# A change to a kernel

A Trainium2 kernel in raw Bass. Each change is traced through the code before it is run; then its result is given, and at the end why.

## The inputs

From the reference program:

~~~python
D_MODEL = 1024
BATCH = 1
SEQ = 512
DEPTH = 2
CTX_LEN = 256
GRID_W = 64
N_EVEN = (DEPTH + 1) // 2
N_ODD = DEPTH // 2
N_MOD = 6
EPS = 1e-6
MIX_WIDTH = D_MODEL
FOURIER_WIDTH = MIX_WIDTH // 2
FOURIER_GROUPS = 4
FOURIER_GROUP_DIM = FOURIER_WIDTH // FOURIER_GROUPS
GLA_HEADS = 4
GLA_VAL_WIDTH = MIX_WIDTH - FOURIER_WIDTH
GLA_DV = GLA_VAL_WIDTH // GLA_HEADS
GLA_DK = GLA_DV // 2
GLA_KEY_WIDTH = GLA_HEADS * GLA_DK
GLA_GATE_RANK = 16
GLA_GATE_TEMP = 16.0
GLA_CHUNK = 64
EVEN_SPLITS = [FOURIER_WIDTH,
               FOURIER_WIDTH + GLA_KEY_WIDTH,
               FOURIER_WIDTH + 2 * GLA_KEY_WIDTH,
               FOURIER_WIDTH + 2 * GLA_KEY_WIDTH + GLA_VAL_WIDTH,
               FOURIER_WIDTH + 2 * GLA_KEY_WIDTH + 2 * GLA_VAL_WIDTH]
EVEN_IN_WIDTH = EVEN_SPLITS[-1] + GLA_GATE_RANK
HEAD_DIM = 128
ATT_HEADS = D_MODEL // HEAD_DIM
ATT_KV_HEADS = 2
ATT_GROUP = ATT_HEADS // ATT_KV_HEADS
Q_WIDTH = ATT_HEADS * HEAD_DIM
Q_BLOCK = 128
CONV_W = 3
def setup_inputs(seed=0):
    out = dict(first_inputs(seed))
    for name, value in second_inputs(seed + 1).items():
        if name != "x":
            out[name + "_2"] = value
    return out
def setup_inputs(seed=0):
    import zlib
    import numpy as np
    out = dict(_drawn_inputs(seed))
    spreads = {}
    factors = {'g_gla_out': 2.735,
     'g_q': 7.678,
     'g_k': 8.0,
     'rw_lnx_g_2': 3.693,
     'rw_lnx_b_2': 5.011,
     'hg_lb_logits_2': 2.741,
     'hg_norm_g_2': 3.788}
    for name, (base, spread) in spreads.items():
        noise = np.random.default_rng([zlib.crc32(name.encode()), seed]).standard_normal(out[name].shape)
        drawn = base * np.exp(spread * noise) if base else spread * noise
        out[name] = jnp.asarray(drawn.astype(out[name].dtype))
    for name, factor in factors.items():
        out[name] = (out[name] * factor).astype(out[name].dtype)
    return out
~~~

## The kernel

This version passes the check below. Parts that the changes do not touch are left out, as marked.

~~~python
from contextlib import ExitStack
from math import exp
import concourse.bass as bass
from concourse import mybir
F32 = mybir.dt.float32
I32 = mybir.dt.int32
# ... lines 7 to 13 stand in the diff
LAT, CTX = 512, 256
T = LAT + CTX
TT = T // P
N_MOD = 6
MT = N_MOD * KD
# ... lines 19 to 24 stand in the diff
ROUTE_SCALE = 2.5
COLS = [
    ("bmod", 3 * MT), ("gmix", 2 * KD), ("gffn", 2 * KD), ("gfin", KD), ("g1_2", KD), ("g2_2", KD), ("gfin_2", KD),
    ("c", 4 * KD), ("bgate", 2 * 2), ("ggla", 4), ("gqk", 10),
    ("fcw", 2 * 3 * 2 * KF), ("fcb", 2 * 2 * KF),
    ("rwconv", 9 * 12), ("w0", 8), ("a0", 8), ("k_k", 4), ("k_a", 4), ("r_k", 4), ("lnx_g", 4), ("lnx_b", 4),
    ("lb", 2 * 2 * 4), ("hgn", 1),
]
COL = {}
_at = 0
for _name, _n in COLS:
    COL[_name] = _at
    _at += _n
# ... lines 38 to 40 left out
for _name, _n in [("cols", NCOL), ("mod", 3 * 2 * MT), ("gsc", 6 * 2 * KD), ("ident", P), ("ones", P), ("bones", P),
                  ("rw_masks", T), ("rst64", T), ("misc", 32), ("X", KD * T), ("A", KD * T), ("W", 2 * KF * P),
# ... lines 43 to 50 left out
def stage(nc, name, names, early=None):
    st = ExitStack()
    sems = {n: nc.alloc_semaphore(f"{name}_{n}") for n in names.split()}
    sems.update(early or {})
    st.callback(nc.all_engine_barrier)
    st.callback(lambda: nc.clear_and_free_semaphores(list(sems.values())))
    return st, sems
# ... lines 58 to 69 left out
def kernel_program(nc, io):
    top = ExitStack()
    with top:
        ar = top.enter_context(nc.sbuf_tensor("arena", [P, ARENA], F32))
        ps = top.enter_context(nc.psum_tensor("psum", [P, 8, 512], F32))
# ... lines 75 to 85 left out
        m["cols"] = at(OFF["cols"], NCOL)
# ... lines 87 to 91 left out
        m["misc"] = at(OFF["misc"], 32)
        m["X"], m["A"] = at(OFF["X"], KD, T), at(OFF["A"], KD, T)
# ... lines 94 to 119 left out
        project(nc, m, "dn1", down, H, [LAT] * KD, residual(m, LAT, 1, 5), squares=LAT, then=rwp,
                also=lambda sp: load_ctx(sp, m, io, ctx), gain=COL["gfin"], ctx=ctx)
# ... lines 122 to 127 left out
        hgrn_in(nc, m, hgp, Norm(m, T, 4, (2, 0), kept=True))
# ... lines 129 to 131 left out
        early = {n: nc.alloc_semaphore("rou_" + n) for n in ("w", "wsg", "wsd")}
# ... lines 133 to 140 left out
class Mods:
    def __init__(self, m, io, passes, slots, banks):
# ... lines 143 to 145 left out
        self.SEMS = " mdm mdr mdt mde mdg " + " ".join(f"mdw{u}" for u in range(self.R)) + " "
# ... lines 147 to 179 left out
    def add(self, dve, s, u):
        m, n = self.m, self.passes[u]
        l, t = n // MOD_PASSES, n % MOD_PASSES
        cols, mod = m["cols"], m["mod"]
# ... lines 184 to 186 left out
        for v in range(2):
            dve.tensor_tensor(mod[:, l, v, t * 16:(t + 1) * 16].rearrange("p (j c) -> p j c", j=4), turned[:, v, :, :],
                              cols[:, b:b + 16].rearrange("p (j c) -> p j c", j=4), ADD).then_inc(s["mde"], 1)
        if t != 1:
# ... lines 191 to 193 left out
            for v in range(2):
                dve.scalar_tensor_tensor(m["gsc"][:, 2 * l + t // 2, v * KD:(v + 1) * KD], mod[:, l, v, k * KD:(k + 1) * KD],
                                         1.0, cols[:, g:g + KD], ADD, MUL).then_inc(s["mdg"], 1)
# ... lines 197 to 203 left out
def first_modulations(nc, m, io, then):
    mods = Mods(m, io, [0], [BIG + u * MOD_PASS for u in range(KD)], [0])
    st, s = stage(nc, "mod", "const x zero sc own sq ss" + mods.SEMS)
    cols, X = m["cols"], m["X"]
    silu_c = m["at"](OFF["silu"], 2, KD, 32)
    ss, sq = m["at"](NRM_SS, T), m["at"](NRM_SQ, 2, T)
    with st, nc.Block() as block:
        @block.sync
        def _(sp):
            sp.dma_start(cols, io["cols"]).then_inc(s["const"], 16)
            mods.begin(sp, s)
            then.begin(m, sp)
        @block.gpsimd
        def _(pool):
            pool.dma_start(X, io["xT"].rearrange("(k p) n -> p k n", p=P)).then_inc(s["x"], 16)
            for name in ("ident", "ones", "bones", "rw_masks", "rst64"):
                pool.dma_start(m[name], io[name]).then_inc(s["x"], 16)
            pool.wait_ge(s["x"], 16 * 6)
        @block.scalar
        def _(act):
            act.wait_ge(s["const"], 16)
            act.wait_ge(s["zero"], 1)
            cv = cols[:, COL["c"]:COL["c"] + 4 * KD].rearrange("p (g v k) -> p g k v", g=2, v=2)
            act.activation(silu_c[:, 0, :, 0:2], cv[:, 0, :, :], ACT.Silu)
            act.activation(silu_c[:, 1, :, 0:2], cv[:, 1, :, :], ACT.Silu).then_inc(s["sc"], 1)
            act.wait_ge(s["x"], 16 * 6)
            for k in range(KD):
                if k >= 3:
                    act.wait_ge(s["ss"], k - 2)
                act.activation(ss if k == 0 else sq[:, k % 2, :], X[:, k, :], ACT.Square).then_inc(s["sq"], 1)
            mods.rows(act, s, 0)
        @block.tensor
        def _(pe):
            pe.wait_ge(s["sc"], 1)
            for i in range(KD):
                mods.step(pe, s, i)
            pe.wait_ge(s["x"], 16 * 6)
            mods.turn(pe, s, 0)
        @block.vector
        def _(dve):
            dve.memset(silu_c, 0.0).then_inc(s["zero"], 1)
            own = Count(dve, s["own"])
            own.done(dve.memset(m["misc"][:, 0:1], EPS))
            own.done(dve.memset(m["misc"][:, 1:2], GN_EPS))
            own.done(dve.memset(m["misc"][:, 2:3], 0.0))
            own.done(dve.memset(m["misc"][:, 3:4], 1.0))
            own.done(dve.memset(m["misc"][:, 4:5], EPS * EPS))
            for k in range(1, KD):
                dve.wait_ge(s["sq"], k + 1)
                if k >= 2:
                    dve.wait_ge(s["ss"], k - 1)
                dve.tensor_tensor(ss, ss, sq[:, k % 2, :], ADD).then_inc(s["ss"], 1)
            dve.wait_ge(s["const"], 16)
            mods.add(dve, s, 0)
# ... lines 258 to 261 left out
NRM_KEPT = OFF["silu"]
# ... lines 263 to 296 left out
class Pairs:
    KH = KD // 2
    RAW = (OFF["W"], OFF["W"] + KF * P)
    SUMS = {1: OFF["W"] + KF * P + 4 * KH * P, 2: OFF["W"] + 4 * KH * P}
    SEMS = "mm ws tb t4 c1 c2 c7 c11 c12 c21 c22 "
# ... lines 302 to 333 left out
    def sums(self, pool, m, s, p):
# ... lines 335 to 341 left out
        pool.tensor_tensor(s2, s1, a11, SUB).then_inc(s["ws"], 1)
        pool.tensor_tensor(a21, a11, a21, SUB).then_inc(s["ws"], 1)
    def last_sum(self, pool, m, s, p):
# ... lines 345 to 347 left out
        pool.tensor_tensor(a12, a12, self.piece(m, p, 5), SUB).then_inc(s["ws"], 1)
class Halves:
    def __init__(self, m, src, kh, n, t2, t3, t4):
        self.src, self.kh, self.h = src, kh, n // 2
        self.T = {x: m["at"](o, kh, n // 2) for x, o in ((2, t2), (3, t3), (4, t4))}
# ... lines 353 to 357 left out
    def sums(self, dve, s):
        t1, t2, b22 = self.block(0, 1), self.T[2], self.block(1, 1)
        dve.tensor_tensor(t1, t1, self.block(0, 0), SUB).then_inc(s["tb"], 1)
        dve.wait_ge(s["tb"], 1)
        dve.tensor_tensor(t2, b22, t1, SUB).then_inc(s["tb"], 1)
        dve.wait_ge(s["tb"], 2)
        dve.tensor_tensor(self.T[3], t2, self.block(0, 0), SUB).then_inc(s["tb"], 1)
    def behind_norm(self, dve, s):
        t1, t2, b22 = self.block(0, 1), self.T[2], self.block(1, 1)
        dve.wait_ge(s["na"], 4)
        dve.tensor_tensor(t1, t1, self.block(0, 0), SUB).then_inc(s["tb"], 1)
        dve.wait_ge(s["tb"], 1)
        dve.wait_ge(s["na"], 6)
        dve.tensor_tensor(t2[:, 0:2, :], b22[:, 0:2, :], t1[:, 0:2, :], SUB)
        dve.wait_ge(s["na"], 8)
        dve.tensor_tensor(t2[:, 2:4, :], b22[:, 2:4, :], t1[:, 2:4, :], SUB).then_inc(s["tb"], 1)
        dve.wait_ge(s["tb"], 2)
        dve.tensor_tensor(self.T[3], t2, self.block(0, 0), SUB).then_inc(s["tb"], 1)
    def last_sum(self, pool, s):
# ... lines 377 to 383 stand in the diff
        self.root = m["at"](NRM_KEPT if kept else NRM_SQ, T)[:, 0:n]
    def pe(self, pe, s):
        if not self.kept:
# ... lines 387 to 394 stand in the diff
        for k in range(KD):
            act.wait_ge(s["nxn"], k + 1)
            for j, a, b in [(0, 0, LAT)] + ([(1, LAT, T)] if self.n == T else []):
                o = act.activation(m["A"][:, k, a:b], self.xn[:, k % 2, a:b], ACT.Identity,
                                   scale=m["gsc"][:, self.gsc, KD + k:KD + k + 1] if j else latent[:, k:k + 1],
                                   bias=m["mod"][:, self.shift[0], j, self.shift[1] * KD + k:self.shift[1] * KD + k + 1])
# ... lines 401 to 413 stand in the diff
        self.gain = m["cols"][:, gain:gain + KD]
        self.logs, self.root, self.apart = at(BIG + 28 * T, T + LAT), at(BIG + 30 * T, T), at(BIG + 31 * T, LAT)
        self.plain, self.first, self.both = at(NRM_RT, LAT), at(NRM_RT, LAT), m["misc"][:, 8:8 + KD]
    def pe(self, pe, s):
        wide_sums(pe, self.m, s, T)
        pe.matmul(self.m["ps"][:, 5, :], self.m["ones"], self.plain, start=True, stop=True).then_inc(s["nbc"], 1)
    def act(self, act, s):
        m, ps, misc, logs = self.m, self.m["ps"], self.m["misc"], self.logs
        act.activation(misc[:, 30:31], misc[:, 3:4], ACT.Ln)
        act.wait_ge(s["nbc"], 1)
        act.activation(logs[:, 0:LAT], ps[:, 6, :], ACT.Ln, scale=1.0 / D, bias=misc[:, 4:5])
        act.activation(logs[:, LAT:T], ps[:, 7, 0:CTX], ACT.Ln, scale=1.0 / D, bias=misc[:, 0:1])
        act.wait_ge(s["nbc"], 2)
        act.activation(logs[:, T:T + LAT], ps[:, 5, :], ACT.Ln, scale=1.0 / D, bias=misc[:, 0:1]).then_inc(s["nlg"], 1)
        act.wait_ge(s["nlg"], 1)
        act.activation(self.root, logs[:, 0:T], ACT.Exp, scale=-0.5).then_inc(s["nrs"], 1)
        act.activation(self.first, logs[:, T:T + LAT], ACT.Exp, scale=-0.5).then_inc(s["nrs"], 1)
        act.wait_ge(s["ngg"], 1)
        self.modulate(act, s, self.both)
        kept = m["at"](NRM_KEPT, T)
        act.activation(kept[:, LAT:T], logs[:, LAT:T], ACT.Exp, scale=-0.5)
        act.wait_ge(s["ndl"], 1)
# ... lines 436 to 442 stand in the diff
        x = self.m["X"][:, k, 0:LAT]
        dve.scalar_tensor_tensor(x, x, self.gain[:, k:k + 1], self.first, MUL, MUL)
def wide_sums(pe, m, s, n):
    ss = m["at"](NRM_SS, T)
    mm = pe.matmul(m["ps"][:, 6, :], m["ones"], ss[:, 0:LAT], start=True, stop=True)
# ... lines 448 to 459 stand in the diff
    engines = [evac(t)[0] for t in range(N)]
    sq, ss = m["at"](NRM_SQ, 2, T), m["at"](NRM_SS, T)
    kinds = [(ss, sq)] if gain is None else [(m["at"](NRM_RT, LAT), sq), (ss, m["at"](NRM_XN, 2, T))]
    S = len(kinds)
    with st, nc.Block() as block:
        @block.sync
        def _(sp):
            feed.rest(m, sp, s["mm"])
            if also is not None:
                also(sp)
            if then is not None:
                then.behind(m, sp, feed, s["mm"])
        @block.tensor
        def _(pe):
            if norm is not None:
                norm.pe(pe, s)
            for t in range(N):
# ... lines 477 to 480 left out
                if norm is not None and t == 3:
                    pe.wait_ge(s["nxn"], KD)
                for k in range(kt):
                    if norm is not None and t == 0:
                        pe.wait_ge(s["na"], k + 1)
# ... lines 486 to 491 left out
        def _(act):
            if norm is not None:
                norm.act(act, s)
            for t in range(N):
                if engines[t] == "act":
                    act.wait_ge(s["mm"], t + 1)
                    evac(t)[1](act, s, t % 4).then_inc(s["act"], 1)
                if squares is not None:
                    act.wait_ge(s["dve"], t + 1)
                    if t >= 3:
                        act.wait_ge(s["ss"], S * (t - 2))
                    for j, (total, one) in enumerate(kinds):
                        out = total[:, 0:squares] if t == 0 else one[:, t % 2, 0:squares]
                        scale = m["cols"][:, gain + t:gain + t + 1] if j else 1.0
                        act.activation(out, m["X"][:, t, 0:squares], ACT.Square, scale=scale).then_inc(s["sq"], 1)
        @block.gpsimd
        def _(pool):
            if ctx is not None:
                pool.wait_ge(s["ctx"], 16)
                X = m["X"]
                c, q = ss[:, LAT:T], sq[:, 0, LAT:T]
                pool.tensor_tensor(c, X[:, 0, LAT:T], X[:, 0, LAT:T], MUL).then_inc(s["cs"], 1)
                for k in range(1, KD):
                    if k > 1:
                        pool.wait_ge(s["cs"], k)
                    pool.tensor_tensor(q, X[:, k, LAT:T], X[:, k, LAT:T], MUL).then_inc(s["cx"], 1)
                    pool.wait_ge(s["cx"], k)
                    pool.wait_ge(s["cs"], k)
                    pool.tensor_tensor(c, c, q, ADD).then_inc(s["cs"], 1)
        @block.vector
        def _(dve):
            if norm is not None:
                norm.dve(dve, s)
            def add(t):
# ... lines 526 to 531 left out
            for t in range(N):
# ... lines 533 to 535 left out
                if squares is not None and t >= 2:
                    add(t - 1)
            if squares is not None:
                add(N - 1)
            if gain is not None:
                dve.wait_ge(s["ss"], S * (N - 1))
                dve.scalar_tensor_tensor(ss[:, 0:LAT], kinds[0][0], EPS, ss[:, 0:LAT], MUL, ADD)
def pair_bank(ps, q, x, h):
    return ps[:, 3 * (q % 2) + {1: 0, 6: 0, 5: 0, 3: 0, 2: 1, 7: 2, 4: 2}[x], 0:h]
def join(nc, m, name, feed, b, n, layer, which, parts, then=None, also=None, gain=None, ctx=None):
    st, s = stage(nc, name, Pairs.SEMS + "own sq ss cx cs", {**feed.sems, **(ctx or {})})
    ps, X, h, N, KH = m["ps"], m["X"], n // 2, feed.n, feed.KH
    sq, ss = m["at"](NRM_SQ, 2, T), m["at"](NRM_SS, T)
    kinds = [(ss, sq)] if gain is None else [(m["at"](NRM_RT, LAT), sq), (ss, m["at"](NRM_XN, 2, T))]
# ... lines 550 to 554 left out
    with st, nc.Block() as block:
        @block.sync
        def _(sp):
            feed.rest(m, sp, s)
            if also is not None:
                also(sp, s)
            if then is not None:
                sp.wait_ge(s["ws"], 4 * N)
                then.behind(m, sp, feed, s["mm"])
# ... lines 564 to 597 left out
        def _(pool):
# ... lines 599 to 604 left out
            if ctx is not None:
                pool.wait_ge(s["ctx"], 16)
                c, one = ss[:, LAT:T], sq[:, 0, LAT:T]
                pool.tensor_tensor(c, X[:, 0, LAT:T], X[:, 0, LAT:T], MUL).then_inc(s["cs"], 1)
                for k in range(1, KD):
                    if k > 1:
                        pool.wait_ge(s["cs"], k)
                    pool.tensor_tensor(one, X[:, k, LAT:T], X[:, k, LAT:T], MUL).then_inc(s["cx"], 1)
# ... lines 613 to 616 left out
        def _(act):
            def square(j):
# ... lines 619 to 624 left out
                for i, (total, one) in enumerate(kinds):
                    out = total[:, 0:n] if j == 0 else one[:, j % 2, 0:n]
                    scale = m["cols"][:, gain + tiles[j]:gain + tiles[j] + 1] if i else 1.0
                    act.activation(out, X[:, tiles[j], 0:n], ACT.Square, scale=scale).then_inc(s["sq"], 1)
# ... lines 629 to 645 left out
        def _(dve):
# ... lines 647 to 650 left out
            def add(j):
# ... lines 652 to 690 left out
def pair_banks(ps, b, n):
    return ps[:, 2 * b:2 * b + 2, :].rearrange("p a c -> p (a c)")[:, 0:n]
# ... lines 693 to 703 left out
                ins = dve.scalar_tensor_tensor(x, m["ps"][:, 2 * b + j, 0:e - a], g, x, MUL, ADD)
# ... lines 705 to 707 left out
def ffn_up(nc, m, layer, n, feed, norm, then, mods):
    st, s = stage(nc, f"up{layer}", Norm.SEMS + Pairs.SEMS + "cg cv tg tv own sl hv" + mods.SEMS, feed.sems)
    ps, cols, at = m["ps"], m["cols"], m["at"]
# ... lines 711 to 722 left out
    with st, nc.Block() as block:
        @block.sync
        def _(sp):
            mods.begin(sp, s)
            for q in range(KF):
                sp.wait_ge(s["mm"], feed.made[q, 3])
                if q + 2 < KF:
                    feed.load(m, sp, q + 2)
                for i in (2 * q, 2 * q + 1):
                    if mods.R <= i < mods.N:
                        mods.load(sp, s, i)
                if q == KF - 3:
                    break
            sp.wait_ge(s["ws"], 4 * KF)
            then.behind(m, sp, feed, s["mm"])
        @block.tensor
        def _(pe):
# ... lines 740 to 777 left out
            for j, x in enumerate((1, 2)):
                for k in range(4):
                    pe.wait_ge(s["na"], 4 * j + k + 1)
# ... lines 781 to 794 left out
        def _(pool):
            feed.sums(pool, m, s, 0)
            b.last_sum(pool, s)
            feed.last_sum(pool, m, s, 0)
            for q in range(1, KF):
                feed.sums(pool, m, s, q)
                feed.last_sum(pool, m, s, q)
        @block.scalar
        def _(act):
# ... lines 804 to 810 left out
            for q in range(KF):
# ... lines 812 to 829 left out
                act.activation(H[:, q, 0:n], U[:, 0, 0:n], ACT.Identity, scale=column(q, 0, 1), bias=column(q, 0, None)
# ... lines 831 to 835 left out
                act.activation(value[:, 0:n], U[:, 1, 0:n], ACT.Identity, scale=column(q, 1, 1), bias=column(q, 1, None)
# ... lines 837 to 839 left out
        def _(dve):
# ... lines 841 to 861 left out
            for q in range(KF):
# ... lines 863 to 874 left out
                if q >= 2 and u and k == 0 and u <= len(mods.passes):
                    mods.add(dve, s, u - 1)
                dve.wait_ge(s["cg"], q + 1)
                taps(q, 0, U[:, 0, :], H[:, q, :], "tg")
                dve.wait_ge(s["cv"], q + 1)
                taps(q, 1, U[:, 1, :], value, "tv")
            gated(KF - 1)
def norm_only(nc, m, name, norm):
    st, s = stage(nc, name, Norm.SEMS)
    with st, nc.Block() as block:
        @block.tensor
        def _(pe):
            norm.pe(pe, s)
        @block.scalar
        def _(act):
            norm.act(act, s)
        @block.vector
# ... lines 892 to 898 stand in the diff
        def _(sp):
            for k in range(KD):
                sp.wait_ge(s["x"], k + 1)
                sp.dma_start(io["out"][k * P:(k + 1) * P, :], X[:, k, 0:LAT]).then_inc(s["y"], 16)
            sp.wait_ge(s["y"], 16 * KD)
# ... lines 904 to 917 stand in the diff
EV_U = BIG
EV_Q = BIG + 4 * T
EV_K = BIG + 6 * T
EV_R = BIG + 8 * T
EV_V = BIG + 12 * T
EV_Z = BIG + 16 * T
EV_CUM = EV_Z + T
EV_Q_HAT = EV_CUM + 4 * T
EV_VT = EV_Q_HAT + 4 * T
EV_G = EV_VT + 4 * T
EV_WG = OFF["W"] + 5 * KD * P
GL_STEP = NRM_RT + 8
GL_REF = GL_STEP + 4 * (T // 64)
# ... lines 931 to 941 left out
def even_in(nc, m, io, feed, norm, early, mods):
    st, s = stage(nc, "evi", Norm.SEMS + "wg mm act ab gm ex ln ls cu mid ep en vt vtc own g gp" + mods.SEMS, {**feed.sems})
    ps, at, cols = m["ps"], m["at"], m["cols"]
# ... lines 945 to 955 left out
    def bias(n):
        return cols[:, COL["bgate"] + n:COL["bgate"] + n + 1]
    def chunks(n):
        return cum[:, n, :].rearrange("p (a c) -> p a c", c=RW_C)
    with st, nc.Block() as block:
        @block.sync
        def _(sp):
            sp.dma_start(wg[0:16, :, :], io["w_gla_gate"].rearrange("d r n -> r d n")).then_inc(s["wg"], 16)
            mods.begin(sp, s)
            feed.rest(m, sp, s["mm"], lambda w: mods.between(sp, s, 0, w))
            sp.dma_start(at(GL_DFT, 2 * P), io["dft128"]).then_inc(early["dft"], 16)
            for name, dst in fourier_tables(m).items():
                n = dst.shape[1] * dst.shape[2]
                lo = {"cos_lat": 0, "sin_lat": 4 * LAT, "cos_ctx": 8 * LAT, "sin_ctx": 8 * LAT + 2 * CTX}[name]
                if lo < feed.slots * KD * P:
                    sp.wait_ge(s["mm"], feed.last_over(lo, lo + n))
                if lo + n > feed.slots * KD * P:
                    sp.wait_ge(s["mdm"], mods.N)
                if lo + n > EV_WG - OFF["W"]:
                    sp.wait_ge(s["gp"], 4)
                sp.dma_start(dst, io[name].rearrange("(k p) n -> p k n", p=P)).then_inc(early["tab"], 16)
        @block.tensor
        def _(pe):
            norm.pe(pe, s)
            for j, job in enumerate(EV_JOBS):
# ... lines 981 to 1004 left out
                for x in range(KD):
                    if t == 0:
                        pe.wait_ge(s["na"], x + 1)
# ... lines 1008 to 1011 left out
                if t == 0:
                    pe.wait_ge(s["nxn"], KD)
# ... lines 1014 to 1019 left out
        def _(act):
            def logs():
                for n in range(4):
                    if n == 0:
                        act.wait_ge(s["ab"], 4)
                    act.activation(cum[:, n, :], cum[:, n, :], ACT.Exp, scale=-1.0).then_inc(s["ex"], 1)
                for n in range(4):
                    act.wait_ge(s["ex"], n + 1)
                    act.activation(cum[:, n, :], cum[:, n, :], ACT.Ln, bias=m["misc"][:, 3:4]).then_inc(s["ln"], 1)
            def decays(d):
                for n in (2 * d, 2 * d + 1):
                    act.wait_ge(s["mid"], n + 1)
                    act.activation(q_hat[:, n, :], cum[:, n, :], ACT.Exp, scale=1.0 / 16).then_inc(s["ep"], 1)
                    act.wait_ge(s["ep"], n + 1)
                    act.activation(cum[:, n, :], cum[:, n, :], ACT.Exp, scale=-1.0 / 16).then_inc(s["en"], 1)
            norm.act(act, s)
            for j, (kind, i) in enumerate(EV_JOBS):
                if kind == "vt":
                    continue
                x = pair_banks(ps, j % 3, T)
                if kind == "g":
                    act.wait_ge(s["gp"], i + 1)
                    act.activation(cum[:, i, :], x, ACT.Abs, bias=bias(i)).then_inc(s["ab"], 1)
# ... lines 1043 to 1052 left out
            act.activation(step, step, ACT.Exp, scale=1.0 / 16)
        @block.vector
        def _(dve):
            norm.dve(dve, s)
            own = Count(dve, s["own"])
            def centre(n):
# ... lines 1059 to 1062 left out
                own.link(dve.tensor_tensor(fall[:, n, :], x[:, :, last], ref[:, n, :], SUB))
                dve.tensor_tensor(x, x, ref[:, n, :].rearrange("p (a c) -> p a c", c=1).to_broadcast([P, RW_NC, RW_C]), SUB
                                  ).then_inc(s["mid"], 1)
            def sums():
                for n in range(4):
                    dve.wait_ge(s["ln"], n + 1)
                    dve.tensor_tensor(q_hat[:, n, :], q_hat[:, n, :], cum[:, n, :], SUB).then_inc(s["ls"], 1)
# ... lines 1070 to 1074 left out
            for j, (kind, i) in enumerate(EV_JOBS):
                x = pair_banks(ps, j % 3, T)
                if kind == "g":
                    dve.wait_ge(s["ab"], i + 1)
                    dve.tensor_scalar(q_hat[:, i, :], x, bias(i), 0.0, ADD, ALU.min).then_inc(s["gm"], 1)
# ... lines 1080 to 1091 left out
            dve.memset(m["misc"][:, 31:32], 0.0).then_inc(s["g"], 1)
# ... lines 1093 to 1098 left out
def fourier(nc, m, early):
    st, s = stage(nc, "fft", "g gc o oc", early)
    at, ps, A = m["at"], m["ps"], m["A"]
# ... lines 1102 to 1105 left out
    with st, nc.Block() as block:
# ... lines 1107 to 1136 left out
        def _(act):
            for g in range(4):
                act.wait_ge(s["g"], g + 1)
                if g >= 2:
                    act.wait_ge(s["o"], g - 1)
                act.activation(G[:, g % 2, :, :].rearrange("p t c -> p (t c)"),
                               ps[:, 3 * (g % 2):3 * (g % 2) + 3, :].rearrange("p a c -> p (a c)"), ACT.Copy).then_inc(s["gc"], 1)
        @block.vector
        def _(dve):
            for g in range(4):
                dve.wait_ge(s["o"], g + 1)
                dve.tensor_copy(A[:, g, :], pair_banks(ps, 3, T)).then_inc(s["oc"], 1)
# ... lines 1149 to 1156 left out
def gla_scan(nc, m, then):
    st, s = stage(nc, "gls", "sc sm tr trc up o oa ov zt z init sq")
    at, ps = m["at"], m["ps"]
# ... lines 1160 to 1170 left out
    N = 2 * RW_NC
# ... lines 1172 to 1195 left out
        def _(sp):
            then.begin(m, sp)
# ... lines 1198 to 1282 left out
GL_SS = NRM_XN
GL_ROOT = GL_SS + 24
def gla_out(nc, m):
    st, s = stage(nc, "glo", "rt rs x tr")
    at, ps = m["at"], m["ps"]
    C = RW_C
    O = at(GL_O, RW_NC, 2, P)
    ss, root, rstd = at(GL_SS, 2 * RW_NC), at(GL_ROOT, 2 * RW_NC), at(GL_ROOT + 2 * RW_NC, RW_NC, 2)
    r = at(EV_R, 4, T)
    groups = [(c0, p) for c0 in (0, 4, 8) for p in range(2)]
    with st, nc.Block() as block:
        @block.tensor
        def _(pe):
            for n, (c0, p) in enumerate(groups):
                for e in range(4):
                    pe.wait_ge(s["x"], 4 * n + e + 1)
                    mm = pe.transpose(ps[:, n, e * P:(e + 1) * P], O[:, c0 + e, p, :], m["ident"])
                mm.then_inc(s["tr"], 1)
        @block.scalar
        def _(act):
            act.activation(root, ss, ACT.Sqrt, scale=1.0 / P, bias=m["misc"][:, 0:1]).then_inc(s["rt"], 1)
            act.wait_ge(s["rs"], 1)
            for c0, p in groups:
                for c in range(c0, c0 + 4):
                    act.activation(O[:, c, p, :], O[:, c, p, :], ACT.Identity, scale=rstd[:, c, p:p + 1]).then_inc(s["x"], 1)
        @block.vector
        def _(dve):
            dve.wait_ge(s["rt"], 1)
            dve.reciprocal(rstd.rearrange("p a b -> p (a b)"), root).then_inc(s["rs"], 1)
            for n, (c0, p) in enumerate(groups):
                dve.wait_ge(s["tr"], n + 1)
                x = ps[:, n, :].rearrange("p (c h i) -> p h c i", c=4, h=2)
                for h in range(2):
                    j = 2 * p + h
                    gain = m["cols"][:, COL["ggla"] + j:COL["ggla"] + j + 1]
                    gate = r[:, j, c0 * C:(c0 + 4) * C].rearrange("p (c i) -> p c i", c=4)
                    dst = m["A"][:, 4 + j, c0 * C:(c0 + 4) * C].rearrange("p (c i) -> p c i", c=4)
                    dve.scalar_tensor_tensor(dst, x[:, h, :, :], gain, gate, MUL, MUL)
# ... lines 1321 to 1337 left out
def qkv_in(nc, m, io, feed, norm):
    st, s = stage(nc, "qkv", Norm.SEMS + "tab mm sq sm krt kr rope fin wide kn vc vt vo qrt own", feed.sems)
    ps, at, cols = m["ps"], m["at"], m["cols"]
# ... lines 1341 to 1346 left out
    scale = float(P) ** -0.5
# ... lines 1348 to 1353 left out
    with st, nc.Block() as block:
        @block.sync
        def _(sp):
            sp.dma_start(cos, io["rope_cos"]).then_inc(s["tab"], 16)
            sp.dma_start(sin, io["rope_sin"]).then_inc(s["tab"], 16)
            feed.rest(m, sp, s["mm"])
        @block.tensor
        def _(pe):
            def sums(kind, i):
                n = turned(kind, i)
                if n == 0:
                    pe.wait_ge(s["nxn"], KD)
# ... lines 1366 to 1372 left out
            for j, (kind, i) in enumerate(QKV_JOBS):
# ... lines 1374 to 1391 left out
                else:
                    feed.arrived(pe, f)
                    for k in range(KD):
                        if f == 0:
                            pe.wait_ge(s["na"], k + 1)
# ... lines 1397 to 1407 left out
        def _(act):
            norm.act(act, s)
            f = 0
            for j, (kind, i) in enumerate(QKV_JOBS):
# ... lines 1412 to 1415 left out
                if kind in "kq":
# ... lines 1417 to 1419 left out
                    act.activation(sq[:, n % 2, 0:w], pair_banks(ps, b, w), ACT.Square).then_inc(s["sq"], 1)
                if kind == "v":
                    act.activation(dst[:, 10 + i, :], pair_banks(ps, b, T), ACT.Copy).then_inc(s["vc"], 1)
# ... lines 1423 to 1426 left out
                if kind == "vt":
                    act.wait_ge(s["vt"], i + 1)
                    act.activation(at(AT_V, 2, T)[:, i, :], pair_banks(ps, b, T), ACT.Copy).then_inc(s["vo"], 1)
            act.wait_ge(s["sm"], 10)
            act.activation(qroot, ps[:, 7, 0:32], ACT.Sqrt, scale=1.0 / P, bias=m["misc"][:, 0:1]).then_inc(s["qrt"], 1)
        @block.vector
        def _(dve):
# ... lines 1434 to 1436 left out
            for j, (kind, i) in enumerate(QKV_JOBS):
# ... lines 1438 to 1456 left out
                if kind == "kn":
# ... lines 1458 to 1460 left out
                    dve.tensor_tensor(x, x, pair_banks(ps, b, T), MUL).then_inc(s["kn"], 1)
# ... lines 1462 to 1465 left out
def attention(nc, m, io, then):
    st, s = stage(nc, "att", "sco mx nm ex rs pn tr ptc pv oe")
    at, ps = m["at"], m["ps"]
# ... lines 1469 to 1475 left out
    N = 32
    with st, nc.Block() as block:
        @block.sync
        def _(sp):
            then.begin(m, sp)
# ... lines 1481 to 1536 left out
        def _(dve):
            def maxima(g):
# ... lines 1539 to 1543 left out
                dve.tensor_reduce(x[:, 2:3], pair_banks(ps, g % 2, T), AX.X, ALU.max).then_inc(s["mx"], 1)
# ... lines 1545 to 1567 left out
RW_NC = T // RW_C
# ... lines 1569 to 1572 left out
def rwkv_in(nc, m, feed, norm, loads):
    st, s = stage(nc, "rwp", Norm.SEMS + TwoNorms.SEMS + "mm cv own t sq sum pw lg rt act", feed.sems)
    ps, at, cols = m["ps"], m["at"], m["cols"]
# ... lines 1576 to 1585 left out
    with st, nc.Block() as block:
        @block.sync
        def _(sp):
            feed.rest(m, sp, s["mm"])
            sp.wait_ge(s["nxn"], KD)
            loads(sp)
        @block.tensor
        def _(pe):
            norm.pe(pe, s)
            for j, job in enumerate(RW_JOBS):
# ... lines 1596 to 1599 left out
                if j == 2:
                    pe.wait_ge(s["nlg"], 1)
                if j == 3:
                    pe.wait_ge(s["nxn"], KD)
# ... lines 1604 to 1610 left out
                for k in range(KD):
                    if t == 0:
                        pe.wait_ge(s["na"], k + 1)
# ... lines 1614 to 1619 left out
        def _(act):
            norm.act(act, s)
            for j, (kind, i) in enumerate(RW_JOBS):
# ... lines 1623 to 1625 left out
                if (kind, i) == ("c", 8):
                    for p in range(4):
                        act.wait_ge(s["pw"], p + 1)
                        act.activation(rs[:, p, :], rs[:, p, :], ACT.Ln).then_inc(s["lg"], 1)
                    for p in range(4):
                        act.wait_ge(s["lg"], p + 1)
                        act.activation(rs[:, p, :], rs[:, p, :], ACT.Exp, scale=-0.5).then_inc(s["rt"], 1)
# ... lines 1633 to 1638 left out
        def _(dve):
# ... lines 1640 to 1662 left out
            for j, (kind, i) in enumerate(RW_JOBS):
                if kind == "c":
# ... lines 1665 to 1668 left out
                    if 4 <= i < 8:
                        dve.wait_ge(s["cv"], tiles.index(i) + 1)
                        c = COL["k_k"] + i - 4
                        dve.tensor_scalar(kk[:, i - 4, :], flat[:, i, :], cols[:, c:c + 1], None, MUL).then_inc(s["t"], 1)
                if kind == "s":
                    dve.wait_ge(s["sum"], i + 1)
                    dve.tensor_scalar(rs[:, i, :], pair_banks(ps, j % 4, T), 1e-24, None, ALU.max).then_inc(s["pw"], 1)
# ... lines 1676 to 1679 left out
def rwkv_gates(nc, m, io, early):
    st, s = stage(nc, "rwg", "pw pa sw sa cu ex t1 ka ea ep en own", early)
    at, ps, cols = m["at"], m["ps"], m["cols"]
# ... lines 1683 to 1687 left out
    N = 8
    def hat(which, n):
        return at(which[n % 2] + n // 2 * T, T)
    with st, nc.Block() as block:
        @block.tensor
        def _(pe):
            pe.wait_ge(s["gw"], 32)
            for n in range(N):
                d, p = n % 2, n // 2
                rows = slice(64 * d, 64 * d + 64)
                for w, x, b, made, taken in ((w2, wd, 0, "pw", "sw"), (a2, ad, 2, "pa", "sa")):
                    if n:
                        pe.wait_ge(s[taken], n)
                    lhsT = w[rows, p * P:(p + 1) * P]
                    pe.matmul(ps[:, b, :], lhsT, x[rows, 0:LAT], start=True, stop=True)
                    pe.matmul(ps[:, b + 1, 0:CTX], lhsT, x[rows, LAT:T], start=True, stop=True).then_inc(s[made], 1)
        @block.scalar
        def _(act):
            def gates(n):
# ... lines 1707 to 1709 left out
                act.activation(hat(RW_A_HAT, n), pair_banks(ps, 0, T), ACT.Sigmoid, bias=cols[:, c:c + 1]).then_inc(s["sw"], 1)
                act.wait_ge(s["pa"], n + 1)
                c = COL["a0"] + 4 * d + p
                act.activation(hat(RW_R_HAT, n), pair_banks(ps, 1, T), ACT.Sigmoid, bias=cols[:, c:c + 1]).then_inc(s["sa"], 1)
# ... lines 1714 to 1785 left out
def rwkv_scan(nc, m, io, early):
    st, s = stage(nc, "rws", RW_SEMS, early)
    at, ps = m["at"], m["ps"]
# ... lines 1789 to 1816 left out
    N = 2 * RW_NC
# ... lines 1818 to 1823 left out
        d, c, _ = item(j)
# ... lines 1825 to 1844 left out
    with st, nc.Block() as block:
# ... lines 1846 to 2041 left out
        def _(dve):
# ... lines 2043 to 2045 left out
            def add(dst, b, other, half=0):
# ... lines 2047 to 2125 left out
def rwkv_out(nc, m, io, then):
    st, s = stage(nc, "rwo", "w mm1 mm2 mm3 yc sq lg rt t1 yn af fin own")
    at, ps, cols = m["at"], m["ps"], m["cols"]
# ... lines 2129 to 2133 left out
    with st, nc.Block() as block:
        @block.sync
        def _(sp):
            sp.dma_start(g2, io["rw_g2_2"]).then_inc(s["w"], 16)
            then.begin(m, sp, RW_PREFETCH)
# ... lines 2139 to 2185 left out
        def _(dve):
# ... lines 2187 to 2195 left out
            def normed(p):
                dve.wait_ge(s["rt"], p + 1)
                dve.tensor_tensor(y[:, p, :], y[:, p, :], rs[:, p % 2, :], MUL).then_inc(s["yn"], 1)
# ... lines 2199 to 2221 left out
def hgrn_in(nc, m, feed, norm):
    st, s = stage(nc, "hgp", Norm.SEMS + "mm act d lb ln cu mid ep en own g", feed.sems)
    ps, at, cols = m["ps"], m["at"], m["cols"]
# ... lines 2225 to 2233 left out
    N = len(sizes)
# ... lines 2235 to 2240 left out
        def _(sp):
            feed.rest(m, sp, s["mm"])
# ... lines 2243 to 2337 left out
def hgrn_scan(nc, m):
    st, s = stage(nc, "hgs", "sc sm tr trc up o oe zt z init y")
    at, ps = m["at"], m["ps"]
# ... lines 2341 to 2351 left out
    N = 2 * RW_NC
# ... lines 2353 to 2357 left out
        d, c, _ = item(j)
        return at(HG_K + (4 * d + p) * T + c * C, C)[H[h], :]
    def q_hat(j, p, h):
        d, c, _ = item(j)
# ... lines 2362 to 2373 left out
        def _(sp):
            sp.dma_start(m["A"][:, 0:4, 0:LAT], at(HG_Y, 4, LAT)).then_inc(s["y"], 16)
            sp.wait_ge(s["y"], 16)
# ... lines 2377 to 2415 left out
        def _(act):
            for j in range(N):
                act.wait_ge(s["tr"], j + 1)
                if j >= 2:
                    act.wait_ge(s["up"], j - 1)
                if j >= 10:
                    act.wait_ge(s["o"], j - 9)
                act.activation(kvT[j % 2].rearrange("p a b c -> p (a b c)"), ps[:, 2 + j % 2, :], ACT.Copy).then_inc(s["trc"], 1)
# ... lines 2424 to 2457 left out
def hgrn_out(nc, m, io, then):
    st, s = stage(nc, "hgo", "sq mm lg rt a")
    at, ps = m["at"], m["ps"]
    O, r = at(OFF["A"] + 4 * T, 4, T), at(HG_G, 4, LAT)
    sq, rs = at(HG_CUM, 4, LAT), at(HG_CUM + 4 * LAT, 4, LAT)
    gain = m["cols"][:, COL["hgn"]:COL["hgn"] + 1]
    with st, nc.Block() as block:
        @block.sync
        def _(sp):
            then.begin(m, sp)
        @block.scalar
        def _(act):
            for h in range(4):
                act.activation(sq[:, h, :], O[:, h, 0:LAT], ACT.Square).then_inc(s["sq"], 1)
            for h in range(4):
                act.wait_ge(s["mm"], h + 1)
                act.activation(rs[:, h, :], ps[:, h, :], ACT.Ln, scale=1.0 / 64, bias=m["misc"][:, 0:1]).then_inc(s["lg"], 1)
            for h in range(4):
                act.wait_ge(s["lg"], h + 1)
                act.activation(rs[:, h, :], rs[:, h, :], ACT.Exp, scale=-0.5).then_inc(s["rt"], 1)
        @block.tensor
        def _(pe):
            for h in range(4):
                pe.wait_ge(s["sq"], h + 1)
                pe.matmul(ps[:, h, :], m["bones"], sq[:, h, :], start=True, stop=True).then_inc(s["mm"], 1)
        @block.vector
        def _(dve):
            for h in range(4):
                x = O[:, h, 0:LAT]
                dve.wait_ge(s["rt"], h + 1)
                dve.scalar_tensor_tensor(x, x, gain, rs[:, h, :], MUL, MUL).then_inc(s["a"], 1)
                dve.wait_ge(s["a"], h + 1)
                dve.tensor_tensor(x, x, r[:, h, :], MUL)
# ... lines 2491 to 2513 left out
    st, s = stage(nc, "rou", "mm sg fo scc tu own gt tt tc row0 row1 pos cnt eb ebr z gu si up hd ht htc dn yc shy", early)
    at, ps, A = m["at"], m["ps"], m["A"]
    wgu, wdn = at(SH_W, KD, 2, 256), at(SH_W + 4096, 2, D)
    rw, rb, lower = at(RT_RW, KD, NE), at(RT_RB, NE), at(RT_LOWER, NE)
    before, qnum, iota = at(RT_BEFORE, P), at(RT_QNUM, 2, 5), at(RT_IOTA, P)
# ... lines 2519 to 2566 left out
        def _(sp):
            for t in range(4):
                sp.wait_ge(s["tc"], t + 1)
                sp.dma_start(io["h2"][t * P:(t + 1) * P, :], rows[:, t % 2, :]).then_inc(s[f"row{t % 2}"], 16)
            for t in range(SH_EARLY):
                sp.wait_ge(s["yc"], 2 * t + 2)
                sp.dma_start(io["yshared"][t * P:(t + 1) * P, :], ys[t]).then_inc(s["shy"], 16)
            sp.wait_ge(s["row0"], 32)
            sp.wait_ge(s["row1"], 32)
            sp.wait_ge(s["shy"], 16 * SH_EARLY)
# ... lines 2577 to 2663 left out
        def _(pool):
            for t in range(SH_EARLY):
                pool.wait_ge(s["si"], t + 1)
                pool.wait_ge(s["up"], t + 1)
                if t:
                    pool.wait_ge(s["ht"], t)
                pool.tensor_tensor(hid, sg, su, MUL).then_inc(s["hd"], 1)
# ... lines 2671 to 2767 left out
def experts(nc, m, io):
    NS = 3
    SH = LAT // P - SH_EARLY
    st, s = stage(nc, "moe", "tab wa0 wa1 wa2 wb0 wb1 wb2 wc0 wc1 wc2 gu si hd ht htc dns use yc0 yc1 oh im ix own "
                  "ga0 ga1 ga2 tr trc sc0 sc1 sc2 shy pw all va ids fs0 fs1 fs2 fs3 ft fx fd xz x sq ss " + " ".join(f"fl{n}" for n in range(8)))
    at, ps, A, X = m["at"], m["ps"], m["A"], m["X"]
# ... lines 2774 to 2817 left out
    def over(e, sub, before=None):
# ... lines 2819 to 2873 left out
                pool.tensor_tensor(m["misc"][:, 31:32], m["misc"][:, 2:3], m["misc"][:, 2:3], ADD).then_inc(s["pw"], 1)
# ... lines 2875 to 2907 left out
            pool.tensor_tensor(m["misc"][:, 30:31], m["misc"][:, 2:3], m["misc"][:, 2:3], ADD).then_inc(s["all"], 1)
# ... lines 2909 to 3108 left out
def kernel(**inputs):
# ... lines 3110 to 3128 left out
    cols = []
# ... lines 3130 to 3168 left out
~~~

## The check

Each version is built for the chip and then run in the instruction-level simulator with its race detector on. The run must end, and the outputs must be finite and agree with the reference within bounds. A version can fail by a data race, a semaphore race, a deadlock, NaN or inf, wrong values, a read of memory that it has not written, or a refusal by the build. The simulator fills memory that was never written with NaN and refuses most reads of bytes that still belong to an earlier tile.

## Change 1, to the kernel above

~~~diff
--- before.py
+++ after.py
@@ -7,7 +7,7 @@
 ALU = mybir.AluOpType
 ACT = mybir.ActivationFunctionType
 AX = mybir.AxisListType
-MUL, ADD, SUB = ALU.mult, ALU.add, ALU.subtract
+MUL, ADD, SUB, POW = ALU.mult, ALU.add, ALU.subtract, ALU.pow
 P = 128
 D = 1024
 KD = D // P
@@ -19,6 +19,7 @@
 DFF = 2816
 KF = DFF // P
 EPS = 1e-6
+ROOT_D = float(D) ** 0.5
 TAU = exp(-0.5)
 GN_EPS = 1e-5 * 64
 NE = 64
@@ -377,7 +378,7 @@
         pool.wait_ge(s["tb"], 2)
         pool.tensor_tensor(self.T[4], self.block(1, 0), self.T[2], SUB).then_inc(s["t4"], 1)
 class Norm:
-    SEMS = "nlg nrs nbc nxn na "
+    SEMS = "nrs nbc nxn na "
     def __init__(self, m, n, gsc, shift, kept=False):
         self.m, self.n, self.gsc, self.shift, self.kept = m, n, gsc, shift, kept
         self.xn = m["at"](NRM_XN, 2, T)
@@ -387,8 +388,6 @@
             wide_sums(pe, self.m, s, self.n)
     def act(self, act, s):
         m = self.m
-        if not self.kept:
-            wide_roots(act, m, s, self.root, self.n)
         self.modulate(act, s, m["gsc"][:, self.gsc, 0:KD])
     def modulate(self, act, s, latent):
         m = self.m
@@ -401,13 +400,16 @@
             o.then_inc(s["na"], 1)
     def dve(self, dve, s):
         if not self.kept:
-            dve.wait_ge(s["nrs"], 1)
+            wide_roots(dve, self.m, s, self.root, self.n)
+        self.normed(dve, s, 1.0 if self.kept else ROOT_D)
+    def normed(self, dve, s, scale):
         for k in range(KD):
             if k >= 2:
                 dve.wait_ge(s["na"], k - 1)
-            dve.tensor_tensor(self.xn[:, k % 2, 0:self.n], self.m["X"][:, k, 0:self.n], self.root, MUL).then_inc(s["nxn"], 1)
+            dve.scalar_tensor_tensor(self.xn[:, k % 2, 0:self.n], self.m["X"][:, k, 0:self.n], scale, self.root, MUL, MUL
+                                     ).then_inc(s["nxn"], 1)
 class TwoNorms(Norm):
-    SEMS = "ngg ndl "
+    SEMS = "nlg ngg ndl "
     def __init__(self, m, gsc, shift, gain):
         super().__init__(m, T, gsc, shift)
         at = m["at"]
@@ -436,7 +438,8 @@
         act.activation(kept[:, 0:LAT], self.apart, ACT.Exp, scale=-0.5)
     def dve(self, dve, s):
         dve.tensor_tensor(self.both, self.m["gsc"][:, self.gsc, 0:KD], self.gain, MUL).then_inc(s["ngg"], 1)
-        super().dve(dve, s)
+        dve.wait_ge(s["nrs"], 1)
+        self.normed(dve, s, 1.0)
         dve.wait_ge(s["nrs"], 2)
         dve.tensor_tensor(self.apart, self.logs[:, 0:LAT], self.logs[:, T:T + LAT], SUB).then_inc(s["ndl"], 1)
     def own(self, dve, k):
@@ -448,12 +451,13 @@
     if n == T:
         mm = pe.matmul(m["ps"][:, 7, 0:CTX], m["ones"], ss[:, LAT:T], start=True, stop=True)
     mm.then_inc(s["nbc"], 1)
-def wide_roots(act, m, s, root, n):
-    act.activation(m["misc"][:, 30:31], m["misc"][:, 3:4], ACT.Ln)
-    act.wait_ge(s["nbc"], 1)
-    act.activation(root, pair_banks(m["ps"], 3, n), ACT.Ln, scale=1.0 / D, bias=m["misc"][:, 0:1]).then_inc(s["nlg"], 1)
-    act.wait_ge(s["nlg"], 1)
-    act.activation(root, root, ACT.Exp, scale=-0.5).then_inc(s["nrs"], 1)
+def wide_roots(dve, m, s, root, n):
+    dve.wait_ge(s["nbc"], 1)
+    for a, e, b in ((0, LAT, 6), (LAT, T, 7)):
+        if a < n:
+            out = dve.tensor_scalar(root[:, a:e], m["ps"][:, b, 0:e - a], D * EPS, -0.5, ADD, MUL)
+    out.then_inc(s["nrs"], 1)
+    dve.wait_ge(s["nrs"], 1)
 def project(nc, m, name, feed, src, sizes, evac, norm=None, squares=None, then=None, also=None, gain=None, ctx=None):
     st, s = stage(nc, name, Norm.SEMS + "mm act dve own sq ss cx cs", {**feed.sems, **(ctx or {})})
     ps, kt, N = m["ps"], feed.kt, feed.n
@@ -892,7 +896,7 @@
         def _(dve):
             norm.dve(dve, s)
 def final_norm(nc, m, name, gain, io):
-    st, s = stage(nc, name, "nlg nrs nbc x y")
+    st, s = stage(nc, name, "nrs nbc gains x y")
     X, root = m["X"], m["at"](NRM_XN, LAT)
     with st, nc.Block() as block:
         @block.sync
@@ -904,14 +908,14 @@
         @block.tensor
         def _(pe):
             wide_sums(pe, m, s, LAT)
-        @block.scalar
-        def _(act):
-            wide_roots(act, m, s, root, LAT)
         @block.vector
         def _(dve):
-            dve.wait_ge(s["nrs"], 1)
+            gains = m["misc"][:, 8:8 + KD]
+            dve.tensor_scalar(gains, m["cols"][:, gain:gain + KD], ROOT_D, None, MUL).then_inc(s["gains"], 1)
+            wide_roots(dve, m, s, root, LAT)
+            dve.wait_ge(s["gains"], 1)
             for k in range(KD):
-                dve.scalar_tensor_tensor(X[:, k, 0:LAT], X[:, k, 0:LAT], m["cols"][:, gain + k:gain + k + 1], root,
+                dve.scalar_tensor_tensor(X[:, k, 0:LAT], X[:, k, 0:LAT], gains[:, k:k + 1], root,
                                          MUL, MUL).then_inc(s["x"], 1)
 def load_ctx(sp, m, io, sems):
     sp.dma_start(m["X"][:, :, LAT:T], io["ctx2T"].rearrange("(k p) n -> p k n", p=P)).then_inc(sems["ctx"], 16)
~~~

### Trace

1. Inventory, in diff order.
- `POW` joins the aliases; `ROOT_D = 1024 ** 0.5 = 32` is new.
- `Norm.SEMS` drops `nlg`; `TwoNorms.SEMS` gains it.
- `Norm.act` no longer calls `wide_roots`. `Norm.dve` calls it on the Vector queue, then `normed` with scale 32, or 1.0 when kept.
- `normed` turns `tensor_tensor` into `scalar_tensor_tensor`: X * scale * root into `xn[:, k % 2]`.
- `TwoNorms.dve` waits `nrs` 1 and calls `normed` with 1.0.
- `wide_roots` is rewritten: `tensor_scalar` from PSUM banks 6 and 7 into `root`, with `nrs`.
- `final_norm`: new `gains` in `misc[:, 8:16]`, new semaphore `gains`, and the scalar block is removed.

2. Semaphore names. Every stage with a `TwoNorms` needs `nlg`, `ngg` and `ndl`. `rwkv_in` allocates `Norm.SEMS + TwoNorms.SEMS`, so its `act.wait_ge(s["nlg"], 1)` and `pe.wait_ge(s["nlg"], 1)` find the name, once. `final_norm` allocates "nrs nbc gains x y", and the code in it uses exactly those. The other printed stages with a plain `Norm` have no printed `nlg` use. Names close.

3. Who increments `nrs` now? In a plain `Norm`, `out.then_inc(s["nrs"], 1)` sits on the last `tensor_scalar`; for n = 768 that is the bank 7 piece, for n = 512 the bank 6 piece. Then `dve.wait_ge(s["nrs"], 1)`. With n = 768 the bank 6 piece has no increment of its own. The Trainium skill says a Vector queue is strict FIFO, and the increment is on the later instruction, so value 1 stands for both. In `TwoNorms` the increments still come from ScalarE and reach 2. No deadlock here: PE gives `nbc` 1 after both matmuls, and DVE gets it without depending on ScalarE.

4. Do PSUM banks 6 and 7 get overwritten while DVE reads them? `project` has `pe.wait_ge(s["nxn"], KD)` at t == 3, `even_in` after t == 0, and `qkv_in` before its first sums. `nxn` 8 follows the `nrs` wait on the same DVE queue, so both reads are complete. The same bank reads used to sit before `nxn` through ScalarE, so the cover is unchanged. In `ffn_up` some of the deciding lines are left out.

5. Operand legality. `tensor_scalar` has a single PSUM input, fp32, with immediates, and writes SBUF. `scalar_tensor_tensor` with an immediate `scale` has two SBUF inputs, all starting at partition 0. Slices: `root[:, 0:512]` from `ps[:, 6, 0:512]`, `root[:, 512:768]` from `ps[:, 7, 0:256]`. Shapes agree. `root` at `NRM_SQ` was last used by squares in an earlier stage, which ends in a barrier.

6. `xn` ring. k = 0 and 1 write without a wait, k = 2 waits `na` 1, k = 7 waits `na` 6: slot 1 was last read by modulate k = 5, the sixth increment. Unchanged and closed.

7. `final_norm` gains. DVE writes `misc[:, 8:16]` with `gains` 1 and waits on it before reading. `both` of `TwoNorms` used those bytes in an earlier stage. EPS cells 0 to 4 and `misc[:, 30:31]` do not overlap. The removed ScalarE block held only the roots; nothing printed in this stage waits on another ScalarE increment.

8. What does the new `wide_roots` compute? The old form gave exp(-0.5 * ln(ss / 1024 + EPS)), that is (ss/1024 + EPS)^(-0.5). Rewritten with factor 32, the same number is 32 * (ss + 1024*EPS)^(-0.5). The new line is `D * EPS, -0.5, ADD, MUL`. The two scalars go with the ops in order: add 1024*EPS, then multiply by -0.5. The result is -0.5 * (ss + 0.001), not a power. `POW` is defined in the first hunk and used by no printed line. Is -0.5 perhaps raised elsewhere? The next user is `normed`, which only multiplies by `scale` and `root`. So the reciprocal root is missing.

9. Numbers, first norm on X of about unit size: ss is about 1024, root about -512, and xn about 32 * -512 * x = -1.6e4 * x, where x itself is expected. The sign flips and the magnitude is off by four decades. Wrong from the first unkept norm on.

10. Does it stay finite? With no normalisation, the norm is cubic in X. After the even mixer the part through `fourier` is linear in the projected values, so the residual becomes about 1e3 to 1e4, depending on gates and weights. The norm before the FFN then has ss about 1e9 to 1e11 and gives xn about 16 * ss * X = 1e13 to 1e16. The FFN multiplies a gate path by a value path, so H is about 1e26 to 1e32, and the residual after down is of that order times the gate. The following `ACT.Square` of X gives 1e50 or more, above the fp32 limit of 3.4e38, so inf.

11. Check against smaller gates: even with X of 1e2 before the FFN, ss is 1e7, xn about 1.6e10, H about 1e20, Square about 1e40, again past the limit. Once ss is inf, root is -inf and products with finite X are infinite. The next matmul sums infinities of both signs, which is NaN. `project` in the later layers and the experts repeat the growth, so a finite output is hard to reach.

12. Weighing. Synchronisation, banks and operand rules hold on the printed lines, with some of `ffn_up`'s PE lines unseen. The certain fault is the `MUL` in the second place of `wide_roots`. It gives values wrong by a factor of 1e4 at once, and the missing normalisation should overflow fp32 within the first layer or the next. An overflow is expected to be seen before any comparison of finite outputs. The forecast is inf or NaN on the way, with finite wrong values as second choice.

Verdict before the run: it produces NaN or inf (chance of passing: 2 in 100).

### Result

The version produced NaN or inf.

~~~text
NonfiniteError: dt.float32@arena_set+35107:[[53151, 128], [1, 768]]_acted has 47570 nonfinite elements, 48.39070638020833%
~~~

## Why change 1 failed

Another version passed the same check. Against the failing version (the hunks that bear on the fault; 6 others are left out):

~~~diff
--- before.py
+++ after.py
@@ -7,7 +7,7 @@
 ALU = mybir.AluOpType
 ACT = mybir.ActivationFunctionType
 AX = mybir.AxisListType
-MUL, ADD, SUB, POW = ALU.mult, ALU.add, ALU.subtract, ALU.pow
+MUL, ADD, SUB = ALU.mult, ALU.add, ALU.subtract
 P = 128
 D = 1024
 KD = D // P
@@ -388,6 +388,8 @@
             wide_sums(pe, self.m, s, self.n)
     def act(self, act, s):
         m = self.m
+        if not self.kept:
+            wide_roots(act, m, s, self.root, self.n)
         self.modulate(act, s, m["gsc"][:, self.gsc, 0:KD])
     def modulate(self, act, s, latent):
         m = self.m
@@ -400,16 +402,13 @@
             o.then_inc(s["na"], 1)
     def dve(self, dve, s):
         if not self.kept:
-            wide_roots(dve, self.m, s, self.root, self.n)
-        self.normed(dve, s, 1.0 if self.kept else ROOT_D)
-    def normed(self, dve, s, scale):
+            dve.wait_ge(s["nrs"], 1)
         for k in range(KD):
             if k >= 2:
                 dve.wait_ge(s["na"], k - 1)
-            dve.scalar_tensor_tensor(self.xn[:, k % 2, 0:self.n], self.m["X"][:, k, 0:self.n], scale, self.root, MUL, MUL
-                                     ).then_inc(s["nxn"], 1)
+            dve.tensor_tensor(self.xn[:, k % 2, 0:self.n], self.m["X"][:, k, 0:self.n], self.root, MUL).then_inc(s["nxn"], 1)
 class TwoNorms(Norm):
-    SEMS = "nlg ngg ndl "
+    SEMS = "ngg ndl "
     def __init__(self, m, gsc, shift, gain):
         super().__init__(m, T, gsc, shift)
         at = m["at"]
@@ -451,13 +449,12 @@
     if n == T:
         mm = pe.matmul(m["ps"][:, 7, 0:CTX], m["ones"], ss[:, LAT:T], start=True, stop=True)
     mm.then_inc(s["nbc"], 1)
-def wide_roots(dve, m, s, root, n):
-    dve.wait_ge(s["nbc"], 1)
-    for a, e, b in ((0, LAT, 6), (LAT, T, 7)):
-        if a < n:
-            out = dve.tensor_scalar(root[:, a:e], m["ps"][:, b, 0:e - a], D * EPS, -0.5, ADD, MUL)
-    out.then_inc(s["nrs"], 1)
-    dve.wait_ge(s["nrs"], 1)
+def wide_roots(act, m, s, root, n):
+    act.preload_act_table_set(LOG_EXP)
+    act.wait_ge(s["nbc"], 1)
+    act.activation(root, pair_banks(m["ps"], 3, n), ACT.Ln, scale=1.0 / D, bias=m["misc"][:, 0:1]).then_inc(s["nlg"], 1)
+    act.wait_ge(s["nlg"], 1)
+    act.activation(root, root, ACT.Exp, scale=-0.5).then_inc(s["nrs"], 1)
 def project(nc, m, name, feed, src, sizes, evac, norm=None, squares=None, then=None, also=None, gain=None, ctx=None):
     st, s = stage(nc, name, Norm.SEMS + "mm act dve own sq ss cx cs", {**feed.sems, **(ctx or {})})
     ps, kt, N = m["ps"], feed.kt, feed.n
~~~

`wide_roots` should give (ss/1024 + EPS)^-0.5. The changed line is `dve.tensor_scalar(root[:, a:e], m["ps"][:, b, 0:e - a], D * EPS, -0.5, ADD, MUL)`, so it gives -0.5 * (ss + 0.001024). The second op is a multiply and not a power, and no printed line uses the newly aliased `POW`. With ss near 1024 the root is about -512, and `normed` multiplies by 32, so the normed value is about -16384 times X.

The message names a 768-wide result, likely an activation's, with 47570 of 128 * 768 = 98304 elements nonfinite. Which instruction it is cannot be read from the printed code, because the arena offsets are left out. Candidates are the two gate `ACT.Exp` lines of `decays` in `even_in`, with `scale=1.0 / 16` and `scale=-1.0 / 16`. Their input is gate logs of huge size, likely of both signs after `centre`, and fp32 Exp overflows above roughly 88.

The repair puts `ACT.Ln` with `scale=1.0 / D` and `ACT.Exp` with `scale=-0.5` back into `wide_roots`, called from `Norm.act`, and drops the factor `ROOT_D`. That restores the reciprocal root and cures the fault. The rule is plain arithmetic in the code. A chip would compute the same wrong factor, so it would be harmed too.

The trace in hindsight. Step 8 decided it: it read `ADD, MUL` in order, saw that no power was taken and that `POW` was unused. Step 9 recounts correctly: 32 * -512 = -16384.

Steps 10 and 11 rested on guessed magnitudes and placed the overflow at `ACT.Square` after the FFN. Their products recount as given, but they did not consider the gate `Exp` lines in `even_in`, which come earlier and can overflow on such inputs. The message does not show which instruction it was. Step 4 left `ffn_up` open because some of its PE lines are left out; the result does not settle that. The doubt whether values would stay finite is settled: they do not.

To carry over. When a normalising root moves from Ln and Exp to a two-op `tensor_scalar`, check that the new ops still compute the reciprocal root and not a multiple of the sum, put one typical sum through it, and follow the result to the first Exp that it can overflow.
